# A change to a kernel

A Trainium2 kernel in Tile for eight cores. Each change is traced through the code before it is run; then its result is given, and at the end why.

## The inputs

From the reference program:

~~~python
D_MODEL = 1024
BATCH = 1
SEQ = 512
DEPTH = 1
A_HEADS = 16
A_HEAD_DIM = 64
A_WIDTH = A_HEADS * A_HEAD_DIM
DILATED_PATTERNS = ((128, 1), (512, 4), (2048, 16))
N_BUCKETS = 32
MAX_EXACT = N_BUCKETS // 2
MAX_DISTANCE = 2048
M_HEADS = 4
M_WIDTH = 2 * D_MODEL
M_HEAD_DIM = M_WIDTH // M_HEADS
CONV_K = 4
QKV_BLOCK = 4
CHUNK = 64
EPS = 1e-6
N_IN = 4 * A_WIDTH + 3 * M_WIDTH + 2 * D_MODEL
SPLIT_POINTS = (A_WIDTH, 2 * A_WIDTH, 3 * A_WIDTH, 4 * A_WIDTH, 4 * A_WIDTH + M_WIDTH, 4 * A_WIDTH + 2 * M_WIDTH, 4 * A_WIDTH + 3 * M_WIDTH)
kernel_name = 'hybrid_dilated_attn_mlstm_gated'
_first_inputs = setup_float32
_narrow_inputs = setup_float32
~~~

The reference program's inputs, by name, type and shape, before any split over the cores:

~~~text
x: bfloat16 [1, 512, 1024]
norm_in_g: bfloat16 [1, 1024]
w_in: bfloat16 [1, 1024, 12288]
gate_b: bfloat16 [1, 2048]
conv_w: bfloat16 [1, 4, 2048]
conv_b: bfloat16 [1, 2048]
wq_m: bfloat16 [1, 512, 4, 4]
wk_m: bfloat16 [1, 512, 4, 4]
wv_m: bfloat16 [1, 512, 4, 4]
w_if: bfloat16 [1, 6144, 8]
b_if: bfloat16 [1, 8]
head_norm_g: bfloat16 [1, 2048]
skip_m: bfloat16 [1, 2048]
w_pa: bfloat16 [1, 1024, 1024]
w_pb: bfloat16 [1, 2048, 1024]
w_out: bfloat16 [1, 1024, 1024]
rel_bias: bfloat16 [32, 16]
norm_out_g: bfloat16 [1024]
~~~

## The kernel

This version passes the check below. Parts that the changes do not touch are left out, as marked.

~~~python
import math
import numpy as np
import ml_dtypes
from concourse import mybir
import concourse.bass as bass
from concourse.libnrt import PhysicalAddress, get_dma_mask_from_physical, logical_to_physical_core_id
BF = mybir.dt.bfloat16
F32 = mybir.dt.float32
ACTF = mybir.ActivationFunctionType
ALU = mybir.AluOpType
AX = mybir.AxisListType
GROUPS = [list(range(8))]
EPS = 1e-6
HD = ("core_a", "core_b")
ALL = ("core_a", "core_b", "hbm")
SET_LN = "natural_log_exp_and_others"
def input_shard_spec():
    return {
        "conv_w": (None, None, HD),
        "conv_b": (None, HD),
        "head_norm_g": (None, HD),
        "skip_m": (None, HD),
        "wq_m": (None, HD, None, None),
        "wk_m": (None, HD, None, None),
        "wv_m": (None, HD, None, None),
        "gate_b": (None, ALL),
    }
def _bucket(d):
    if d < 16:
        return d
    v = np.float32(np.log(np.float32(d) / np.float32(16.0)))
    v = np.float32(np.float32(v / np.float32(math.log(2048 / 16))) * np.float32(16.0))
    return min(16 + int(v), 31)
def _consts():
# ... lines 35 to 56 left out
    for c in range(8):
# ... lines 58 to 73 left out
        for r in range(8):
            for lo in range(2):
                pc[c, r * 16 + 8 * lo + hd, 128:256] = 1
                pc[c, r * 16 + 8 * lo + 4 + hd, 256:384] = 1
    return oh.astype(bf), im.astype(bf), pc.reshape(1024, 384).astype(bf)
def kernel(tc, ins, outs):
    nc = tc.nc
# ... lines 81 to 84 left out
    bt_d = nc.dram_tensor("bias_row", [2, 640], F32)
    x_in = ins["x"]
    wv_ = ins["w_in"][0].rearrange("(k p) n -> p k n", p=128)
    with tc.sbuf_pool(name="sb", bufs=1) as sb, tc.sbuf_pool(name="wk", bufs=2) as wk, \
            tc.psum_pool(name="ps", bufs=7) as psp, tc.psum_pool(name="pa", bufs=1) as pap, \
            tc.manual_schedule():
        def ps(shape=(128, 512), dt=F32, name="psb"):
            return psp.tile(list(shape), dt, name=name, tag="ps")
        xs = sb.tile([128, 4, 1024], BF, name="xs")
        xv = x_in[0].rearrange("(a p) d -> p a d", p=128)
        im = sb.tile([128, 517], BF, name="im")
        sv = sb.tile([38, 128], BF, name="sv")
        nc.scalar.preload_act_table_set(SET_LN)
        idn = sb.tile([128, 128], BF, name="idn")
        for t in range(4):
            nc.sync.dma_start(out=xs[:, t, :], in_=xv[:, t, :])
        nc.scalar.dma_start(out=idn[:], in_=im_d[:, 0:128])
        nc.scalar.dma_start(out=sv[0:8, :], in_=ins["norm_in_g"][0].rearrange("(a b) -> a b", b=128))
        ident = idn[:]
        mask4 = im[:, 128:256]
        ones = im[:, 256:384]
        aident = im[:, 384:512]
        pid_g = nc.gpsimd.partition_id()
        h_g = pid_g % 2
        pid_s = nc.sync.partition_id()
        hd_s = pid_s // 2
        oth_s = hd_s * 4 + 1 - pid_s
        zr = sb.tile([128, 512], F32, name="zr")
        kT = sb.tile([128, 512], BF, name="kT")
        va_t = sb.tile([128, 4, 128], BF, name="va_t")
        nc.gpsimd.memset(zr[:], 0.0)
        wifc = sb.tile([128, 6, 8], BF, name="wifc")
        for i in range(3):
            nc.gpsimd.dma_start(out=wifc[:, 2 * i:2 * i + 2], in_=ins["w_if"][0, bass.ds(pid_g * 256 + i * 2048, 256), :].rearrange("(c p) n -> p c n", c=2))
        bifc = sb.tile([128, 8], BF, name="bifc")
        nc.gpsimd.dma_start(out=bifc[:], in_=ins["b_if"][0].partition_broadcast(128))
        nc.gpsimd.dma_start(out=im[:], in_=im_d[:, :])
        pc = sb.tile([128, 384], BF, name="pc")
        nc.gpsimd.dma_start(out=pc[:], in_=pc_d[bass.ds(pid_g * 128, 128), :])
        oh = sb.tile([34, 640], BF, name="oh")
        nc.gpsimd.dma_start(out=oh[:], in_=oh_d[:, :])
        rb = sb.tile([34, 2], BF, name="rb")
# ... lines 127 to 131 left out
        w_a = sb.tile([128, 8, 768], BF, name="w_a", tag="big_a")
        w_xm = w_a[:, :, 0:256]
        w_at = w_a[:, :, 256:768].rearrange("p k (i n) -> p k i n", i=4)
        w_g = sb.tile([128, 8, 256], BF, name="w_g")
# ... lines 136 to 139 left out
        w_oz = sb.tile([128, 2, 8, 512], BF, name="w_oz", tag="big_oz")
        w_o = w_oz[:, 0]
        w_z = w_oz[:, 1]
        def load_oz(a, base, which):
            nc.sync.dma_start(out=w_oz[:, a, :, 256 * which:256 * which + 256], in_=wv_[:, :, bass.ds((pid_s, oth_s)[which] * 256 + base, 256)])
# ... lines 145 to 149 left out
        compc = sb.tile([128, 3, 6, 4], BF, name="compc")
# ... lines 151 to 154 left out
        xmr = sb.tile([128, 2, 516], BF, name="xmr")
        xcr = sb.tile([128, 2, 512], BF, name="xcr")
        gall = sb.tile([128, 512], BF, name="gall")
        gr = sb.tile([128, 8, 2, 64], BF, name="gr")
        yar = sb.tile([128, 8, 64], BF, name="yar")
        ymr = sb.tile([128, 8, 4, 32], BF, name="ymr")
        fall = sb.tile([128, 8, 512], BF, name="fall")
        def pair_send(cc, sem, dst, src):
            for arm in tc.SwitchCoreId([mybir.EngineType.Pool], n=128):
                me = int(arm) % 128
                to = logical_to_physical_core_id(arm.logical ^ 1, arm.node_id_4, trn_type="TRN2")
                pa_ = PhysicalAddress.from_phys(to, node_id=arm.node_id_4)
                mask = get_dma_mask_from_physical(me, to)
                assert mask == 0xFFFF
                cc.remote_dma(dst, src, remote_sem=sem, pid=pa_.pnc, routing_id=pa_.rid, dma_engine_mask=mask)
            cc.wait_inc(sem, 16, acquire=[dst])
        flat = lambda t: t[:].rearrange("p a f -> p (a f)")
        pid_v = nc.vector.partition_id()
        h_v = pid_v % 2
        hd_v = pid_v // 2
        eps_t = sb.tile([128, 1], F32, name="eps_t")
        nc.vector.memset(eps_t[:], EPS)
        one1 = sb.tile([1, 1], F32, name="one1")
        nc.vector.memset(one1[:], 1.0)
        xm = sb.tile([128, 2, 516], BF, name="xm")
        nc.vector.memset(xm[:, :, 0:4], 0.0)
        wz = sb.tile([128, 512], BF, name="wz")
        nc.vector.memset(wz[:], 0.0)
        nc.vector.memset(fall[:], 0.0)
        with tc.collective(replica_groups=GROUPS, shared_outs=[xmr[:], xcr[:], gall[:], gr[:], yar[:], ymr[:], fall[:]], sems=7) as cc:
            sm = cc.sems
            pxm = [ps(name="xmp") for _ in range(2)]
            def keep_warm(n, w=512):
                for _ in range(n):
                    nc.tensor.matmul(pxm[1][:, 0:w], lhsT=wz[:, 0:128], rhs=wz[:, 0:w], start=True, stop=True)
            ss = sb.tile([128, 4], F32, name="ss")
            rx = sb.tile([128, 4], F32, name="rx")
            dr = sb.tile([128, 4, 128], BF, name="dr")
            svt = sb.tile([128, 28], F32, name="svt")
            def xt_mm(p, k, ts):
                for t in ts:
                    nc.tensor.matmul(p[:, 128 * t:128 * t + 128], lhsT=xs[:, t, 128 * k:128 * k + 128], rhs=ident, start=True, stop=True)
            pk = {k: ps(name="xtp") for k in range(5)}
            pk[5] = pap.tile([128, 512], F32, name="xty", tag="yT")
            def rms_dve(t):
                junk = wk.tile([128, 1024], BF, name="junk", tag="sbt")
                nc.vector.tensor_tensor_reduce(out=junk[:], in0=xs[:, t, :], in1=xs[:, t, :], scale=1.0, scalar=0.0, op0=ALU.mult, op1=ALU.add, accum_out=ss[:, t:t + 1])
            def rms_act(t):
                junk = wk.tile([128, 1024], BF, name="junk", tag="sbt")
                nc.scalar.activation(out=junk[:], in_=xs[:, t, :], func=ACTF.Square, accum_out=ss[:, t:t + 1])
# ... lines 205 to 222 left out
            xT = sb.tile([128, 8, 512], BF, name="xT")
            def xt_evac(p, k):
                if k % 2 == 1:
                    nc.vector.tensor_scalar(out=xT[:, k, :], in0=p[:], scalar1=gin(k), scalar2=None, op0=ALU.mult)
                else:
                    nc.scalar.activation(out=xT[:, k, :], in_=p[:], func=ACTF.Copy, scale=gin(k))
# ... lines 229 to 231 left out
            def xt_late(k):
                p = ps(name="xtp")
                xt_mm(p, k, range(4))
                xt_evac(p, k)
            def xm_both(k):
                xm_mm(0, k)
                xm_mm(1, k)
# ... lines 239 to 241 left out
            xTo = sb.tile([128, 8, 256], BF, name="xTo", tag="xTo")
# ... lines 243 to 248 left out
            for q in range(2):
                nc.vector.tensor_scalar(out=dr[:, q, :], in0=ident, scalar1=rx[:, q:q + 1], scalar2=None, op0=ALU.mult)
                nc.scalar.activation(out=dr[:, 2 + q, :], in_=ident, func=ACTF.Copy, scale=rx[:, 2 + q:3 + q])
            xm_both(4)
            xm_both(5)
            rxp = ps(name="rxp")
            for t in range(4):
                nc.tensor.matmul(rxp[:, 128 * t:128 * t + 128], lhsT=ones, rhs=dr[:, t, :], start=True, stop=True)
            svq = ps([128, 28], name="svq")
            nc.tensor.matmul(svq[:], lhsT=sv[:], rhs=perm, start=True, stop=True)
            xm_both(6)
            xm_both(7)
            nc.vector.tensor_copy(svt[:, 8:28], svq[:, 8:28])
            rxb = sb.tile([128, 512], BF, name="rxb")
            nc.scalar.activation(out=rxb[:], in_=rxp[:], func=ACTF.Copy)
            nc.scalar.preload_act_table(ACTF.Silu)
            cdg = sb.tile([128, 2, 4, 128], BF, name="cdg", tag="cdg")
            for c in range(2):
                for tap in range(4):
                    nc.vector.tensor_scalar(out=cdg[:, c, tap, :], in0=ident, scalar1=cw(tap, c), scalar2=None, op0=ALU.mult)
            nc.vector.tensor_tensor(out=xm[:, 0, 4:516], in0=pxm[0][:], in1=rxb[:], op=ALU.mult)
            ev_xm = nc.vector.tensor_tensor(out=xm[:, 1, 4:516], in0=pxm[1][:], in1=rxb[:], op=ALU.mult)
            rxo = sb.tile([128, 256], BF, name="rxo")
            nc.vector.tensor_copy(rxo[:], rxb[:, bass.ds(h_v, 256, step=2)])
            DEP = mybir.DependencyInfo(mybir.DependencyClass.Sync, mybir.DependencyReason.DATA)
            def load_at(i):
                return nc.sync.dma_start(out=w_at[:, :, i, :], in_=wv_[:, :, bass.ds(pid_s * 128 + 1024 * i, 128)])
            def after(d_, i_):
                tc.add_manual_dep(d_.ins, i_.ins.name, DEP, reason="paces the weight stream behind the exchanges")
            after(load_at(1), ev_xm)
            pair_send(cc, sm[0], flat(xmr), flat(xm))
            tho = sb.tile([128, 4, 256], BF, name="tho")
            szm = sb.tile([128, 4, 256], BF, name="szm")
            def own_mm(w, c2):
                p = ps()
                for c in range(2):
                    for k in range(8):
                        nc.tensor.matmul(p[:, 256 * c:256 * c + 256], lhsT=w[:, k, 128 * (2 * c2 + c):128 * (2 * c2 + c) + 128], rhs=xTo[:, k, :], start=(k == 0), stop=(k == 7))
                return p
            def own_act(p, dst, fn, sc, c2):
                pv = p[:].rearrange("p (a b) -> p a b", a=2)
                nc.vector.tensor_tensor(out=pv, in0=pv, in1=rxo[:].unsqueeze(1).to_broadcast([128, 2, 256]), op=ALU.mult)
                return nc.scalar.activation(out=dst[:, 2 * c2:2 * c2 + 2, :], in_=pv, func=fn, scale=sc)
            bp0 = ps([2, 512], name="bp0")
            nc.tensor.matmul(bp0[:], lhsT=rb[:], rhs=oh[:, 0:512], start=True, stop=True)
            bp1 = ps([2, 128], name="bp1")
            nc.tensor.matmul(bp1[:], lhsT=rb[:], rhs=oh[:, 512:640], start=True, stop=True)
            brow = sb.tile([2, 640], F32, name="brow", tag="dd")
            nc.scalar.activation(out=brow[:, 0:512], in_=bp0[:], func=ACTF.Copy)
            nc.scalar.activation(out=brow[:, 512:640], in_=bp1[:], func=ACTF.Copy)
            nc.gpsimd.dma_start(out=bt_d[:, :], in_=brow[:])
            p_o = own_mm(w_o, 0)
            comp = sb.tile([128, 3, 4, 4], BF, name="comp")
            nc.vector.tensor_copy(compc[:, :, 4:6, :], compc[:, :, 0:2, :])
            nc.vector.tensor_copy(comp[:], compc[:, :, bass.ds(h_v * 2, 4), :])
            wexp = sb.tile([128, 6, 4, 8], BF, name="wexp")
            nc.vector.tensor_tensor(out=wexp[:], in0=wifc[:].unsqueeze(2).to_broadcast([128, 6, 4, 8]), in1=im[:, 512:516].unsqueeze(1).unsqueeze(3).to_broadcast([128, 6, 4, 8]), op=ALU.mult)
            wkx = sb.tile([128, 4, 4, 4], BF, name="wkx")
            nc.vector.tensor_tensor(out=wkx[:], in0=comp[:, 1].unsqueeze(2).to_broadcast([128, 4, 4, 4]), in1=im[:, 512:516].unsqueeze(1).unsqueeze(3).to_broadcast([128, 4, 4, 4]), op=ALU.mult)
            nlo = sb.tile([128, 1], F32, name="nlo")
            nc.vector.tensor_copy(nlo[:], im[:, 516:517])
            own_act(p_o, tho, ACTF.Tanh, 0.5, 0)
            wep = ps([128, 256], name="wep")
            nc.tensor.matmul(wep[:, 0:192], lhsT=mask4, rhs=wexp[:].rearrange("p a o n -> p (a o n)"), start=True, stop=True)
            nc.tensor.matmul(wep[:, 192:256], lhsT=mask4, rhs=wkx[:].rearrange("p a o n -> p (a o n)"), start=True, stop=True)
            wtmp = sb.tile([128, 3, 8, 8], F32, name="wtmp")
            for i in range(3):
                nc.vector.tensor_tensor(out=wtmp[:, i], in0=wep[:, 64 * i:64 * i + 64].rearrange("p (q n) -> p q n", n=8), in1=comp[:, i, 0:2].rearrange("p c o -> p (c o)").unsqueeze(2).to_broadcast([128, 8, 8]), op=ALU.mult)
            wpr = sb.tile([128, 3, 2, 8], F32, name="wpr")
            nc.vector.tensor_reduce(out=wpr[:].rearrange("p i c n -> p (i c) n"), in_=wtmp[:].rearrange("p i (c o) n -> p (i c) n o", c=2), axis=AX.X, op=ALU.add)
            wgc = sb.tile([128, 2, 2, 2, 8], BF, name="wgc")
            dup = lambda t: t.unsqueeze(2).to_broadcast([128, 2, 2, 8])
            nc.vector.tensor_tensor(out=wgc[:, 0], in0=dup(wpr[:, 0]), in1=dup(wpr[:, 1]), op=ALU.add)
            nc.vector.tensor_copy(wgc[:, 1], dup(wpr[:, 2]))
            mq4 = sb.tile([128, 4, 4, 4], F32, name="mq4")
            nc.vector.tensor_tensor(out=mq4[:], in0=wep[:, 192:256].rearrange("p (c j o) -> p c j o", c=4, j=4), in1=comp[:, 0].unsqueeze(2).to_broadcast([128, 4, 4, 4]), op=ALU.mult)
            mqf = sb.tile([128, 4, 4], F32, name="mqf")
            nc.vector.tensor_reduce(out=mqf[:].rearrange("p c j -> p (c j)"), in_=mq4[:].rearrange("p c j o -> p (c j) o"), axis=AX.X, op=ALU.add)
            mqk = sb.tile([128, 4, 4], BF, name="mqk")
            nc.vector.tensor_copy(mqk[:], mqf[:])
            bd = sb.tile([128, 2, 4, 32, 4], BF, name="bd")
            bdm = lambda i, c: bd[:, i, c].rearrange("p g o -> p (g o)")
            def bd_build(i, w):
                for c in range(4):
                    nc.gpsimd.tensor_tensor(out=bd[:, i, c], in0=mask4.rearrange("p (g o) -> p g o", o=4), in1=w[:, c].unsqueeze(1).to_broadcast([128, 32, 4]), op=ALU.mult)
            bd_build(1, comp[:, 2])
            xc = sb.tile([128, 2, 512], BF, name="xc")
            for c in range(2):
                p = ps()
                for tap in range(4):
                    nc.tensor.matmul(p[:], lhsT=cdg[:, c, tap, :], rhs=xm[:, c, 1 + tap:513 + tap], start=(tap == 0), stop=(tap == 3))
                ev = nc.scalar.activation(out=xc[:, c, :], in_=p[:], func=ACTF.Silu, bias=cb(c))
                if c == 0:
                    after(load_at(0), ev)
            pair_send(cc, sm[1], flat(xcr), flat(xc))
            gp = ps([16, 512], name="gp")
            for c in range(2):
                nc.tensor.matmul(gp[:], lhsT=wgc[:, 1, c].rearrange("p a n -> p (a n)"), rhs=xm[:, c, 4:516], start=(c == 0), stop=False)
            for c in range(2):
                nc.tensor.matmul(gp[:], lhsT=wgc[:, 0, c].rearrange("p a n -> p (a n)"), rhs=xc[:, c, :], start=False, stop=(c == 1))
            ghi = sb.tile([16, 512], BF, name="ghi")
            gl = sb.tile([16, 512], BF, name="gl")
            nc.vector.tensor_copy(ghi[:], gp[:])
            nc.vector.scalar_tensor_tensor(out=gl[:], in0=ghi[:], scalar=nlo[0:16, :], in1=gp[:], op0=ALU.mult, op1=ALU.add)
            inc = cc.remote_dma_broadcast_einops(gall[:], gl[:], remote_sem=sm[2], repeat="R p f -> S (R p) f")
            cc.wait_inc(sm[2], inc, acquire=[gall[:]])
            mb = sb.tile([128, 2, 512], F32, name="mb")
            bta = bt_d[:, :]
            nc.gpsimd.dma_start(out=mb[:], in_=bass.AP(bta.tensor, 1, [[1, 128], [640, 2], [1, 512]]))
            bd_build(0, mqk)
            biff = sb.tile([128, 2], F32, name="biff")
            nc.vector.tensor_copy(biff[:], bifc[:, bass.ds(hd_v, 2, step=4)])
            nbf = sb.tile([128, 1], F32, name="nbf")
            nc.vector.tensor_scalar(out=nbf[:], in0=biff[:, 1:2], scalar1=-1.0, scalar2=None, op0=ALU.mult)
            ngb = sb.tile([128, 2], F32, name="ngb")
            nc.vector.tensor_scalar(out=ngb[:], in0=svt[:, 26:28], scalar1=-1.0, scalar2=None, op0=ALU.mult)
            xco = sb.tile([128, 4, 256], BF, name="xco")
            nc.vector.tensor_copy(xco[:, 0:2, :], xc[:, :, bass.ds(h_v, 256, step=2)])
            ev_o = own_act(own_mm(w_o, 1), tho, ACTF.Tanh, 0.5, 1)
            nc.scalar.preload_act_table_set(SET_LN)
            nc.vector.tensor_copy(xco[:, 2:4, :], xcr[:, :, bass.ds(h_v, 256, step=2)])
            pairm = sb.tile([128, 128], F32, name="pairm")
            for i in range(2):
                nc.vector.tensor_tensor(out=pairm[:, 64 * i:64 * i + 64], in0=ident[:, 0:64], in1=ident[:, 64:128], op=ALU.add)
            w_pa = sb.tile([128, 8, 1024], BF, name="w_pa")
            w_pb0 = sb.tile([128, 8, 1024], BF, name="w_pb0")
            w_pb1 = sb.tile([128, 8, 1024], BF, name="w_pb1", tag="big_oz")
            wpbv = ins["w_pb"][0].rearrange("(k p) n -> p k n", p=128)
            wpav = ins["w_pa"][0].rearrange("(k p) n -> p k n", p=128)
            wouv = ins["w_out"][0].rearrange("(k p) n -> p k n", p=128)
            after(load_at(2), ev_o)
            load_at(3)
            nc.sync.dma_start(out=w_g[:], in_=wv_[:, :, bass.ds(pid_s * 256 + 10240, 256)])
            for i in range(4):
                nc.sync.dma_start(out=w_pb0[:, 2 * i:2 * i + 2, :], in_=wpbv[:, 2 * i:2 * i + 2, :])
            for i in range(4):
                nc.sync.dma_start(out=w_pb1[:, 2 * i:2 * i + 2, :], in_=wpbv[:, 8 + 2 * i:10 + 2 * i, :])
            xt = sb.tile([128, 512], BF, name="xt")
            gout = sb.tile([128, 512], BF, name="gout")
            xtok = x_in[0, bass.ds(pid_s * 64, 64), :].rearrange("(i h) d -> h i d", h=2)
            for i in range(4):
                nc.sync.dma_start(out=w_pa[:, 2 * i:2 * i + 2, :], in_=wpav[:, 2 * i:2 * i + 2, :])
            w_out = sb.tile([128, 8, 1024], BF, name="w_out", tag="big_a")
            for half in range(2):
                for h in range(2):
                    nc.sync.dma_start(out=xt[64 * half + 32 * h:64 * half + 32 * h + 32, :], in_=xtok[h, :, 512 * half:512 * half + 512])
                nc.sync.dma_start(out=gout[64 * half:64 * half + 64, :], in_=ins["norm_out_g"][512 * half:512 * half + 512].partition_broadcast(64))
            zc = sb.tile([128, 2, 512], BF, name="zc")
            sgm = sb.tile([128, 2, 512], F32, name="sgm", tag="t_c")
            def sigmoid_act(dst, src, tmp, nbias=0.0):
                nc.scalar.activation(out=tmp, in_=src, func=ACTF.Exp, scale=-1.0, bias=nbias)
                nc.scalar.activation(out=tmp, in_=tmp, func=ACTF.Ln, bias=1.0)
                nc.scalar.activation(out=dst, in_=tmp, func=ACTF.Exp, scale=-1.0)
            def z_proj(c2):
                p = own_mm(w_z, c2)
                nc.vector.tensor_tensor(out=zc[:, c2].rearrange("p (a b) -> p a b", a=2), in0=p[:].rearrange("p (a b) -> p a b", a=2), in1=rxo[:].unsqueeze(1).to_broadcast([128, 2, 256]), op=ALU.mult)
            def z_gate(c2):
                sv_ = szm[:, 2 * c2:2 * c2 + 2, :].rearrange("p a b -> p (a b)")
                sigmoid_act(sv_, zc[:, c2], sgm[:, c2])
                nc.gpsimd.tensor_tensor(out=sv_, in0=sv_, in1=zc[:, c2], op=ALU.mult)
            z_proj(0)
            z_gate(0)
# ... lines 411 to 414 left out
            lx = sb.tile([128, 512], F32, name="lx", tag="t_a")
            mn = sb.tile([128, 512], F32, name="mn", tag="t_b")
# ... lines 417 to 421 left out
            Fc = sb.tile([128, 512], F32, name="Fc")
            nc.vector.tensor_tensor_scan(out=Fc[:], data0=mn[:], data1=lx[:], initial=0.0, op0=ALU.add, op1=ALU.subtract)
            av = sb.tile([128, 512], F32, name="av")
            nc.vector.scalar_tensor_tensor(out=av[:], in0=pi[:], scalar=biff[:, 0:1], in1=Fc[:], op0=ALU.add, op1=ALU.subtract)
            Mc = sb.tile([128, 512], F32, name="Mc")
            nc.vector.tensor_tensor_scan(out=Mc[:], data0=av[:], data1=zr[:], initial=0.0, op0=ALU.max, op1=ALU.max)
            z_gate(1)
            ab = sb.tile([128, 4, 256], BF, name="ab")
            bb = sb.tile([128, 4, 256], BF, name="bb")
# ... lines 431 to 436 left out
            qTm = sb.tile([128, 4, 256], BF, name="qTm")
            vm = sb.tile([128, 4, 512], BF, name="vm")
            xcs = lambda c, t: (xc[:, c] if c < 2 else xcr[:, c - 2])[:, 128 * t:128 * t + 128]
            xms = lambda c, t: xm[:, c, 4 + 128 * t:132 + 128 * t] if c < 2 else xmr[:, c - 2, 4 + 128 * t:132 + 128 * t]
            def v_proj(t, dve):
                p = ps()
                for c in range(4):
                    nc.tensor.matmul(p[:, 128 * c:128 * c + 128], lhsT=xms(c, t), rhs=bdm(1, c), start=True, stop=True)
                if dve:
                    nc.vector.tensor_copy(vm[:, t, :], p[:])
                else:
                    nc.scalar.activation(out=vm[:, t, :], in_=p[:], func=ACTF.Copy)
# ... lines 449 to 453 left out
            v_proj(0, False)
            v_proj(1, False)
            def rev(a):
                b = a.rearrange("p (a b) -> p a b", b=128)
                d = [list(z) for z in b.ap]
                return bass.AP(b.tensor, b.offset + 127 * d[2][0], [d[0], d[1], [-d[2][0], 128]])
            acp = ps([128, 4], name="acp")
            for t in range(4):
                nc.tensor.matmul(acp[:, t:t + 1], lhsT=av[0:1, 128 * t:128 * t + 128], rhs=one1[:], start=True, stop=True)
            qT = sb.tile([128, 512], BF, name="qT")
            pq = ps()
            for k in range(8):
                nc.tensor.matmul(pq[:], lhsT=w_at[:, k, 0, :], rhs=xT[:, k, :], start=(k == 0), stop=(k == 7))
            ac = sb.tile([128, 4], F32, name="ac")
            Mo = sb.tile([128, 256], F32, name="Mo")
            em2 = sb.tile([128, 256], F32, name="em2")
            nc.vector.tensor_copy(Mo[:], Mc[:, bass.ds(h_v, 256, step=2)])
            nc.vector.tensor_copy(ac[:], acp[:])
            off = [0, 256, 448, 576]
            dd = sb.tile([128, 640], F32, name="dd", tag="dd")
            for t in range(4):
                n = 256 - 64 * t
                nc.vector.tensor_scalar(out=dd[:, off[t]:off[t] + n], in0=Mo[:, 64 * t:256], scalar1=ac[:, t:t + 1], scalar2=0.0, op0=ALU.subtract, op1=ALU.max)
            ee = sb.tile([128, 640], BF, name="ee")
            nc.scalar.activation(out=ee[:], in_=dd[:], func=ACTF.Exp, scale=-1.0)
            nc.vector.tensor_tensor(out=kT[:], in0=pkk[:], in1=rxb[:], op=ALU.mult)
            nc.vector.scalar_tensor_tensor(out=qT[:].rearrange("p (a b) -> p a b", a=4), in0=rev(pq[:]), scalar=0.125, in1=rev(rxb[:]), op0=ALU.mult, op1=ALU.mult)
            for t in range(4):
                nc.vector.tensor_tensor(out=ee[:, off[t]:off[t] + 64], in0=ee[:, off[t]:off[t] + 64], in1=cmask, op=ALU.mult)
            nc.vector.tensor_tensor(out=em2[:], in0=Mo[:], in1=Fc[:, bass.ds(h_v, 256, step=2)], op=ALU.add)
            nc.scalar.activation(out=em2[:], in_=em2[:], func=ACTF.Exp, scale=-2.0)
            v_proj(2, False)
            v_proj(3, False)
            def att_exp(ti, sc):
                nk = 128 * (ti + 1)
                for a in range(2):
                    sbt, mx = sc[a]
                    pe = wk.tile([128, 128 * (ti + 1)], BF, name="pe%d" % ti)
                    nc.scalar.activation(out=pe[:, 0:nk], in_=sbt[:, 0:nk], func=ACTF.Exp, scale=-1.0, bias=mx[:, 0:1], accum_out=mx[:, 1:2])
                    sc[a] = (pe, mx)
            def att(ti, dve_only=False):
                nk = 128 * (ti + 1)
                sc = []
                for a in range(2):
                    p = ps()
                    nc.tensor.matmul(p[:, 0:nk], lhsT=qT[64 * a:64 * a + 64, 128 * ti:128 * ti + 128], rhs=kT[64 * a:64 * a + 64, 0:nk], start=True, stop=True)
                    sbt = wk.tile([128, 512], F32, name="sbt", tag="sbt")
                    mx = wk.tile([128, 4], F32, name="mx", bufs=8)
                    nc.vector.tensor_tensor_reduce(out=sbt[:, 0:nk], in0=p[:, 0:nk], in1=mb[:, a, 384 - 128 * ti:512], scale=-1.0, scalar=3.0e38, op0=ALU.add, op1=ALU.min, accum_out=mx[:, 0:1])
                    sc.append((sbt, mx))
                if not dve_only:
                    att_exp(ti, sc)
                return sc
            def attd(sc):
                for a in range(2):
                    pe, mx = sc[a]
                    nc.vector.reciprocal(mx[:, 2:3], mx[:, 1:2])
                    dg = wk.tile([128, 128], BF, name="dg", bufs=8)
                    nc.gpsimd.tensor_scalar(out=dg[:], in0=aident, scalar1=mx[:, 2:3], scalar2=None, op0=ALU.mult)
                    sc[a] = (pe, dg)
            def att2(ti, sc):
                nk = 128 * (ti + 1)
                for a in range(2):
                    pe, dg = sc[a]
                    p2 = ps()
                    for st in range(ti + 1):
                        nc.tensor.matmul(p2[:, 128 * st:128 * st + 128], lhsT=pe[:, 128 * st:128 * st + 128], rhs=dg[:], start=True, stop=True)
                    ptt = wk.tile([128, 512], BF, name="ptt", bufs=4)
                    nc.scalar.activation(out=ptt[:, 0:nk], in_=p2[:, 0:nk], func=ACTF.Copy)
                    sc[a] = ptt
            def att3(ti, sc):
                for st in range(ti + 1):
                    for a in range(2):
                        nc.tensor.matmul(yT[64 * a:64 * a + 64, 128 * ti:128 * ti + 128], lhsT=va_t[:, st, 64 * a:64 * a + 64], rhs=sc[a][:, 128 * st:128 * st + 128], start=(st == 0), stop=(st == ti))
            s0 = att(0)
            pt = sb.tile([128, 640], BF, name="pt")
            for t in range(4):
                n = 256 - 64 * t
                p = ps()
                for c in range(4):
                    nc.tensor.matmul(p[:, 0:n], lhsT=xcs(c, t), rhs=qTm[:, c, 64 * t:256], start=(c == 0), stop=(c == 3))
                nc.vector.scalar_tensor_tensor(out=pt[:, off[t]:off[t] + n], in0=p[:, 0:n], scalar=1.0 / math.sqrt(512.0), in1=ee[:, off[t]:off[t] + n], op0=ALU.mult, op1=ALU.mult)
            s1 = att(1)
            dn = ps([128, 256], name="dn")
            for t in range(4):
                n = 256 - 64 * t
                nc.tensor.matmul(dn[:, 64 * t:256], lhsT=ones, rhs=pt[:, off[t]:off[t] + n], start=(t == 0), stop=(t == 3), skip_group_check=True)
            d2 = sb.tile([128, 256], F32, name="d2")
            nc.scalar.activation(out=d2[:], in_=dn[:], func=ACTF.Square)
            uu = sb.tile([128, 2, 4, 256], BF, name="uu", tag="xTo")
            for c in range(4):
                p = ps([128, 256], name="nm")
                for t in range(4):
                    n = 256 - 64 * t
                    nc.tensor.matmul(p[:, 64 * t:256], lhsT=vm[:, t, 128 * c:128 * c + 128], rhs=pt[:, off[t]:off[t] + n], start=(t == 0), stop=(t == 3), skip_group_check=True)
                nc.vector.scalar_tensor_tensor(out=uu[:, 0, c, :], in0=tho[:, c, :], scalar=1.0, in1=p[:], op0=ALU.add, op1=ALU.mult)
                nc.scalar.activation(out=uu[:, 1, c, :], in_=uu[:, 0, c, :], func=ACTF.Square)
            nc.vector.tensor_tensor(out=d2[:], in0=d2[:], in1=em2[:], op=ALU.max)
            nc.vector.tensor_scalar(out=d2[:], in0=d2[:], scalar1=4.0 * EPS, scalar2=2.0 ** 60, op0=ALU.mult, op1=ALU.min)
            s2 = att(2, dve_only=True)
            pz = ps(name="pz")
            for k in range(8):
                nc.tensor.matmul(pz[:], lhsT=w_at[:, k, 3, :], rhs=xT[:, k, :], start=(k == 0), stop=(k == 7))
            st0 = ps([128, 512], name="st0")
            for a in range(2):
                for c in range(4):
                    nc.tensor.matmul(st0[:, 256 * a:256 * a + 256], lhsT=ones, rhs=uu[:, a, c, :], start=(c == 0), stop=(c == 3))
            mu = sb.tile([128, 256], F32, name="mu")
            mub = sb.tile([128, 256], BF, name="mub")
            va = sb.tile([128, 256], F32, name="va")
            rsd = sb.tile([128, 256], BF, name="rsd")
            ysd = sb.tile([128, 8, 4, 32], BF, name="ysd")
            w1 = sb.tile([128, 4, 256], BF, name="w1", tag="cdg")
            bc = lambda t: t[:].unsqueeze(1).to_broadcast([128, 4, 256])
            nc.scalar.activation(out=mu[:], in_=st0[:, 0:256], func=ACTF.Square, scale=1.0 / 512)
            nc.vector.scalar_tensor_tensor(out=va[:], in0=st0[:, 256:512], scalar=1.0 / 512, in1=d2[:], op0=ALU.mult, op1=ALU.add)
            nc.vector.tensor_tensor(out=va[:], in0=va[:], in1=mu[:], op=ALU.subtract)
            nc.vector.tensor_scalar(out=va[:], in0=va[:], scalar1=2.0 ** -60, scalar2=2.0 ** 60, op0=ALU.max, op1=ALU.min)
            nc.scalar.activation(out=va[:], in_=va[:], func=ACTF.Ln)
            nc.scalar.activation(out=rsd[:], in_=va[:], func=ACTF.Exp, scale=-0.5)
            nc.vector.tensor_scalar(out=mub[:], in0=st0[:, 0:256], scalar1=1.0 / 512, scalar2=None, op0=ALU.mult)
            nc.vector.tensor_tensor(out=w1[:], in0=uu[:, 0], in1=bc(mub), op=ALU.subtract)
            nc.vector.tensor_tensor(out=w1[:], in0=w1[:], in1=ab[:], op=ALU.mult)
            nc.vector.tensor_tensor(out=w1[:], in0=w1[:], in1=bc(rsd), op=ALU.mult)
            ev_y = nc.vector.tensor_tensor(out=ysd[:].rearrange("p s c i -> p c s i"), in0=w1[:].rearrange("p c (s i) -> p c s i", s=8), in1=bb[:].rearrange("p c (s i) -> p c s i", s=8), op=ALU.add)
            inc = cc.remote_dma_broadcast_einops(ymr[:].rearrange("p r c t -> p r (c t)"), ysd[:].rearrange("p r c t -> p r (c t)"), remote_sem=sm[5], rearrange="R p S f -> S p R f")
            cc.wait_inc(sm[5], inc, acquire=[ymr[:]])
            for i in range(4):
                d_ = nc.sync.dma_start(out=w_out[:, 2 * i:2 * i + 2, :], in_=wouv[:, 2 * i:2 * i + 2, :])
            pg = [ps(name="pg") for _ in range(2)]
            def g_mm(c):
                for k in range(8):
                    nc.tensor.matmul(pg[c][:], lhsT=w_g[:, k, 128 * c:128 * c + 128], rhs=xT[:, k, :], start=(k == 0), stop=(k == 7))
            att_exp(2, s2)
            attd(s0)
            attd(s1)
            attd(s2)
            nc.vector.tensor_tensor(out=zc[:, 0], in0=pz[:], in1=rxb[:], op=ALU.mult)
            p = ps()
            for t in range(4):
                for k in range(8):
                    nc.tensor.matmul(p[:, 128 * t:128 * t + 128], lhsT=xT[:, k, 128 * t:128 * t + 128], rhs=w_at[:, k, 2, :], start=(k == 0), stop=(k == 7))
            nc.vector.tensor_tensor(out=va_t[:], in0=p[:].rearrange("p (t c) -> p t c", c=128), in1=rx[:].unsqueeze(2).to_broadcast([128, 4, 128]), op=ALU.mult)
            s3 = att(3)
            attd(s3)
            yT = pap.tile([128, 512], F32, name="yT", tag="yT")
            sz = sb.tile([128, 512], BF, name="sz")
            g_mm(0)
            att2(0, s0)
            att2(1, s1)
            sigmoid_act(sz[:], zc[:, 0], sgm[:, 0])
            nc.vector.tensor_tensor(out=sz[:], in0=sz[:], in1=zc[:, 0], op=ALU.mult)
            att2(2, s2)
            g_mm(1)
            att2(3, s3)
            for ti, sc in enumerate((s0, s1, s2, s3)):
                att3(ti, sc)
            ysa = sb.tile([128, 8, 64], BF, name="ysa")
            for h in range(2):
                nc.vector.tensor_tensor(out=ysa[:, :, 32 * h:32 * h + 32], in0=yT[:].rearrange("p (s i h) -> p h s i", s=8, h=2)[:, h], in1=sz[:].rearrange("p (s i h) -> p h s i", s=8, h=2)[:, h], op=ALU.mult)
            inc = cc.remote_dma_broadcast_einops(yar[:], ysa[:], remote_sem=sm[4], rearrange="R p S f -> S p R f")
            cc.wait_inc(sm[4], inc, acquire=[yar[:]])
            gsd = sb.tile([128, 8, 2, 64], BF, name="gsd")
            for c in range(2):
                nc.vector.tensor_tensor(out=pg[c][:], in0=pg[c][:], in1=rxb[:], op=ALU.mult)
            for c in range(2):
                nc.scalar.activation(out=sgm[:, c], in_=pg[c][:], func=ACTF.Exp, scale=-1.0, bias=ngb[:, c:c + 1])
                nc.scalar.activation(out=sgm[:, c], in_=sgm[:, c], func=ACTF.Ln, bias=1.0)
                nc.scalar.activation(out=gsd[:, :, c, :].rearrange("p s (h i) -> p s i h", h=2), in_=sgm[:, c].rearrange("p (s i h) -> p s i h", s=8, h=2), func=ACTF.Exp, scale=-1.0)
            inc = cc.remote_dma_broadcast_einops(gr[:].rearrange("p r c t -> p r (c t)"), gsd[:].rearrange("p r c t -> p r (c t)"), remote_sem=sm[3], rearrange="R p S f -> S p R f")
            cc.wait_inc(sm[3], inc, acquire=[gr[:]])
            pm = ps(name="pm")
            def pm_mm(js):
                for j in js:
                    for k in range(16):
                        hd, et = k // 4, k % 4
                        b0 = ymr[:, 2 * hd, et, :]
                        d = [list(z) for z in b0.ap]
                        rhs = bass.AP(b0.tensor, b0.offset, [d[0], [128 + 32 * ((et + 2) % 4 - et), 2], d[1]])
                        nc.tensor.matmul(pm[:, 64 * j:64 * j + 64], lhsT=(w_pb0, w_pb1)[k // 8][:, k % 8, 128 * j:128 * j + 128], rhs=rhs, start=(k == 0), stop=(k == 15))
            grv = gr[:].rearrange("p r c t -> p (r c) t")
            pm_mm(range(0, 8))
            mg2 = sb.tile([128, 8, 64], F32, name="mg2", tag="t_a")
# ... lines 637 to 641 left out
            mg1 = sb.tile([128, 8, 64], F32, name="mg1", tag="t_b")
            mgs = [sb.tile([128, 4, 64], BF, name="mg%d" % j) for j in range(2)]
# ... lines 644 to 651 left out
            hh = sb.tile([128, 512], F32, name="hh", tag="t_c")
            nc.vector.tensor_tensor(out=hh[:], in0=po[:], in1=xt[:], op=ALU.add)
            hj = sb.tile([128, 512], BF, name="hj")
            so = sb.tile([128, 1], F32, name="so")
# ... lines 656 to 658 left out
            ro = sb.tile([128, 2], F32, name="ro")
            nc.scalar.activation(out=ro[:, 0:1], in_=pso[:], func=ACTF.Ln, scale=1.0 / 1024, bias=eps_t[:])
            nc.scalar.activation(out=ro[:, 1:2], in_=ro[:, 0:1], func=ACTF.Exp, scale=-0.5)
            fin = sb.tile([128, 512], BF, name="fin")
# ... lines 663 to 679 left out
~~~

## The check

Each version is built for the chip and then run in the instruction-level simulator with its race detector on. The run must end, and the outputs must be finite and agree with the reference within bounds. A version can fail by a data race, a semaphore race, a deadlock, NaN or inf, wrong values, a read of memory that it has not written, or a refusal by the build. The simulator fills memory that was never written with NaN and refuses most reads of bytes that still belong to an earlier tile. Tile gives a tile its slot at its first write; tiles of one tag take their slots in the order in which the code first writes them, while other ready work may be reordered; a deadlock over slots is found when the kernel is built.

## Change 1, to the kernel above

~~~diff
--- before.py
+++ after.py
@@ -90,7 +90,7 @@
             tc.manual_schedule():
         def ps(shape=(128, 512), dt=F32, name="psb"):
             return psp.tile(list(shape), dt, name=name, tag="ps")
-        xs = sb.tile([128, 4, 1024], BF, name="xs")
+        xs = sb.tile([128, 4, 1024], BF, name="xs", tag="xs")
         xv = x_in[0].rearrange("(a p) d -> p a d", p=128)
         im = sb.tile([128, 517], BF, name="im")
         sv = sb.tile([38, 128], BF, name="sv")
@@ -275,7 +275,8 @@
                 return nc.sync.dma_start(out=w_at[:, :, i, :], in_=wv_[:, :, bass.ds(pid_s * 128 + 1024 * i, 128)])
             def after(d_, i_):
                 tc.add_manual_dep(d_.ins, i_.ins.name, DEP, reason="paces the weight stream behind the exchanges")
-            after(load_at(1), ev_xm)
+            load_at(1)
+            after(load_at(0), ev_xm)
             pair_send(cc, sm[0], flat(xmr), flat(xm))
             tho = sb.tile([128, 4, 256], BF, name="tho")
             szm = sb.tile([128, 4, 256], BF, name="szm")
@@ -339,7 +340,7 @@
                     nc.tensor.matmul(p[:], lhsT=cdg[:, c, tap, :], rhs=xm[:, c, 1 + tap:513 + tap], start=(tap == 0), stop=(tap == 3))
                 ev = nc.scalar.activation(out=xc[:, c, :], in_=p[:], func=ACTF.Silu, bias=cb(c))
                 if c == 0:
-                    after(load_at(0), ev)
+                    after(load_at(2), ev)
             pair_send(cc, sm[1], flat(xcr), flat(xc))
             gp = ps([16, 512], name="gp")
             for c in range(2):
@@ -376,8 +377,7 @@
             wpbv = ins["w_pb"][0].rearrange("(k p) n -> p k n", p=128)
             wpav = ins["w_pa"][0].rearrange("(k p) n -> p k n", p=128)
             wouv = ins["w_out"][0].rearrange("(k p) n -> p k n", p=128)
-            after(load_at(2), ev_o)
-            load_at(3)
+            after(load_at(3), ev_o)
             nc.sync.dma_start(out=w_g[:], in_=wv_[:, :, bass.ds(pid_s * 256 + 10240, 256)])
             for i in range(4):
                 nc.sync.dma_start(out=w_pb0[:, 2 * i:2 * i + 2, :], in_=wpbv[:, 2 * i:2 * i + 2, :])
@@ -480,8 +480,6 @@
             nc.vector.scalar_tensor_tensor(out=qT[:].rearrange("p (a b) -> p a b", a=4), in0=rev(pq[:]), scalar=0.125, in1=rev(rxb[:]), op0=ALU.mult, op1=ALU.mult)
             for t in range(4):
                 nc.vector.tensor_tensor(out=ee[:, off[t]:off[t] + 64], in0=ee[:, off[t]:off[t] + 64], in1=cmask, op=ALU.mult)
-            nc.vector.tensor_tensor(out=em2[:], in0=Mo[:], in1=Fc[:, bass.ds(h_v, 256, step=2)], op=ALU.add)
-            nc.scalar.activation(out=em2[:], in_=em2[:], func=ACTF.Exp, scale=-2.0)
             v_proj(2, False)
             v_proj(3, False)
             def att_exp(ti, sc):
@@ -491,26 +489,31 @@
                     pe = wk.tile([128, 128 * (ti + 1)], BF, name="pe%d" % ti)
                     nc.scalar.activation(out=pe[:, 0:nk], in_=sbt[:, 0:nk], func=ACTF.Exp, scale=-1.0, bias=mx[:, 0:1], accum_out=mx[:, 1:2])
                     sc[a] = (pe, mx)
-            def att(ti, dve_only=False):
+            def att(ti):
                 nk = 128 * (ti + 1)
                 sc = []
                 for a in range(2):
                     p = ps()
                     nc.tensor.matmul(p[:, 0:nk], lhsT=qT[64 * a:64 * a + 64, 128 * ti:128 * ti + 128], rhs=kT[64 * a:64 * a + 64, 0:nk], start=True, stop=True)
-                    sbt = wk.tile([128, 512], F32, name="sbt", tag="sbt")
+                    sc.append(p)
+                return sc
+            sbts = sb.tile([128, 4, 512], F32, name="sbts", tag="xs")
+            def att_ttr(ti, sc):
+                nk = 128 * (ti + 1)
+                for a in range(2):
+                    p = sc[a]
+                    sbt = sbts[:, (2 * ti + a) % 4]
                     mx = wk.tile([128, 4], F32, name="mx", bufs=8)
                     nc.vector.tensor_tensor_reduce(out=sbt[:, 0:nk], in0=p[:, 0:nk], in1=mb[:, a, 384 - 128 * ti:512], scale=-1.0, scalar=3.0e38, op0=ALU.add, op1=ALU.min, accum_out=mx[:, 0:1])
-                    sc.append((sbt, mx))
-                if not dve_only:
-                    att_exp(ti, sc)
-                return sc
+                    sc[a] = (sbt, mx)
             def attd(sc):
                 for a in range(2):
                     pe, mx = sc[a]
                     nc.vector.reciprocal(mx[:, 2:3], mx[:, 1:2])
                     dg = wk.tile([128, 128], BF, name="dg", bufs=8)
-                    nc.gpsimd.tensor_scalar(out=dg[:], in0=aident, scalar1=mx[:, 2:3], scalar2=None, op0=ALU.mult)
+                    ev = nc.gpsimd.tensor_scalar(out=dg[:], in0=aident, scalar1=mx[:, 2:3], scalar2=None, op0=ALU.mult)
                     sc[a] = (pe, dg)
+                return ev
             def att2(ti, sc):
                 nk = 128 * (ti + 1)
                 for a in range(2):
@@ -526,6 +529,8 @@
                     for a in range(2):
                         nc.tensor.matmul(yT[64 * a:64 * a + 64, 128 * ti:128 * ti + 128], lhsT=va_t[:, st, 64 * a:64 * a + 64], rhs=sc[a][:, 128 * st:128 * st + 128], start=(st == 0), stop=(st == ti))
             s0 = att(0)
+            att_ttr(0, s0)
+            att_exp(0, s0)
             pt = sb.tile([128, 640], BF, name="pt")
             for t in range(4):
                 n = 256 - 64 * t
@@ -533,7 +538,11 @@
                 for c in range(4):
                     nc.tensor.matmul(p[:, 0:n], lhsT=xcs(c, t), rhs=qTm[:, c, 64 * t:256], start=(c == 0), stop=(c == 3))
                 nc.vector.scalar_tensor_tensor(out=pt[:, off[t]:off[t] + n], in0=p[:, 0:n], scalar=1.0 / math.sqrt(512.0), in1=ee[:, off[t]:off[t] + n], op0=ALU.mult, op1=ALU.mult)
+            nc.vector.tensor_tensor(out=em2[:], in0=Mo[:], in1=Fc[:, bass.ds(h_v, 256, step=2)], op=ALU.add)
+            nc.scalar.activation(out=em2[:], in_=em2[:], func=ACTF.Exp, scale=-2.0)
             s1 = att(1)
+            att_ttr(1, s1)
+            att_exp(1, s1)
             dn = ps([128, 256], name="dn")
             for t in range(4):
                 n = 256 - 64 * t
@@ -550,14 +559,26 @@
                 nc.scalar.activation(out=uu[:, 1, c, :], in_=uu[:, 0, c, :], func=ACTF.Square)
             nc.vector.tensor_tensor(out=d2[:], in0=d2[:], in1=em2[:], op=ALU.max)
             nc.vector.tensor_scalar(out=d2[:], in0=d2[:], scalar1=4.0 * EPS, scalar2=2.0 ** 60, op0=ALU.mult, op1=ALU.min)
-            s2 = att(2, dve_only=True)
-            pz = ps(name="pz")
-            for k in range(8):
-                nc.tensor.matmul(pz[:], lhsT=w_at[:, k, 3, :], rhs=xT[:, k, :], start=(k == 0), stop=(k == 7))
+            attd(s0)
+            attd(s1)
+            s2 = att(2)
+            att_ttr(2, s2)
+            att_exp(2, s2)
+            pva = ps()
+            def va_mm(ts):
+                for t in ts:
+                    for k in range(8):
+                        nc.tensor.matmul(pva[:, 128 * t:128 * t + 128], lhsT=xT[:, k, 128 * t:128 * t + 128], rhs=w_at[:, k, 2, :], start=(k == 0), stop=(k == 7))
+            va_mm((0, 1))
             st0 = ps([128, 512], name="st0")
             for a in range(2):
                 for c in range(4):
                     nc.tensor.matmul(st0[:, 256 * a:256 * a + 256], lhsT=ones, rhs=uu[:, a, c, :], start=(c == 0), stop=(c == 3))
+            va_mm((2, 3))
+            pz = ps(name="pz")
+            for k in range(8):
+                nc.tensor.matmul(pz[:], lhsT=w_at[:, k, 3, :], rhs=xT[:, k, :], start=(k == 0), stop=(k == 7))
+            s3 = att(3)
             mu = sb.tile([128, 256], F32, name="mu")
             mub = sb.tile([128, 256], BF, name="mub")
             va = sb.tile([128, 256], F32, name="va")
@@ -578,34 +599,32 @@
             ev_y = nc.vector.tensor_tensor(out=ysd[:].rearrange("p s c i -> p c s i"), in0=w1[:].rearrange("p c (s i) -> p c s i", s=8), in1=bb[:].rearrange("p c (s i) -> p c s i", s=8), op=ALU.add)
             inc = cc.remote_dma_broadcast_einops(ymr[:].rearrange("p r c t -> p r (c t)"), ysd[:].rearrange("p r c t -> p r (c t)"), remote_sem=sm[5], rearrange="R p S f -> S p R f")
             cc.wait_inc(sm[5], inc, acquire=[ymr[:]])
-            for i in range(4):
-                d_ = nc.sync.dma_start(out=w_out[:, 2 * i:2 * i + 2, :], in_=wouv[:, 2 * i:2 * i + 2, :])
             pg = [ps(name="pg") for _ in range(2)]
             def g_mm(c):
                 for k in range(8):
                     nc.tensor.matmul(pg[c][:], lhsT=w_g[:, k, 128 * c:128 * c + 128], rhs=xT[:, k, :], start=(k == 0), stop=(k == 7))
-            att_exp(2, s2)
-            attd(s0)
-            attd(s1)
-            attd(s2)
+            ev_d = attd(s2)
+            for i in range(4):
+                d_ = nc.sync.dma_start(out=w_out[:, 2 * i:2 * i + 2, :], in_=wouv[:, 2 * i:2 * i + 2, :])
+                if i == 1:
+                    after(d_, ev_d)
+            att_ttr(3, s3)
+            nc.vector.tensor_tensor(out=va_t[:], in0=pva[:].rearrange("p (t c) -> p t c", c=128), in1=rx[:].unsqueeze(2).to_broadcast([128, 4, 128]), op=ALU.mult)
             nc.vector.tensor_tensor(out=zc[:, 0], in0=pz[:], in1=rxb[:], op=ALU.mult)
-            p = ps()
-            for t in range(4):
-                for k in range(8):
-                    nc.tensor.matmul(p[:, 128 * t:128 * t + 128], lhsT=xT[:, k, 128 * t:128 * t + 128], rhs=w_at[:, k, 2, :], start=(k == 0), stop=(k == 7))
-            nc.vector.tensor_tensor(out=va_t[:], in0=p[:].rearrange("p (t c) -> p t c", c=128), in1=rx[:].unsqueeze(2).to_broadcast([128, 4, 128]), op=ALU.mult)
-            s3 = att(3)
-            attd(s3)
             yT = pap.tile([128, 512], F32, name="yT", tag="yT")
             sz = sb.tile([128, 512], BF, name="sz")
             g_mm(0)
             att2(0, s0)
             att2(1, s1)
+            att_exp(3, s3)
+            attd(s3)
+            att2(2, s2)
+            nc.vector.tensor_tensor(out=pg[0][:], in0=pg[0][:], in1=rxb[:], op=ALU.mult)
             sigmoid_act(sz[:], zc[:, 0], sgm[:, 0])
             nc.vector.tensor_tensor(out=sz[:], in0=sz[:], in1=zc[:, 0], op=ALU.mult)
-            att2(2, s2)
             g_mm(1)
             att2(3, s3)
+            nc.vector.tensor_tensor(out=pg[1][:], in0=pg[1][:], in1=rxb[:], op=ALU.mult)
             for ti, sc in enumerate((s0, s1, s2, s3)):
                 att3(ti, sc)
             ysa = sb.tile([128, 8, 64], BF, name="ysa")
@@ -614,8 +633,6 @@
             inc = cc.remote_dma_broadcast_einops(yar[:], ysa[:], remote_sem=sm[4], rearrange="R p S f -> S p R f")
             cc.wait_inc(sm[4], inc, acquire=[yar[:]])
             gsd = sb.tile([128, 8, 2, 64], BF, name="gsd")
-            for c in range(2):
-                nc.vector.tensor_tensor(out=pg[c][:], in0=pg[c][:], in1=rxb[:], op=ALU.mult)
             for c in range(2):
                 nc.scalar.activation(out=sgm[:, c], in_=pg[c][:], func=ACTF.Exp, scale=-1.0, bias=ngb[:, c:c + 1])
                 nc.scalar.activation(out=sgm[:, c], in_=sgm[:, c], func=ACTF.Ln, bias=1.0)
~~~

### Trace

1. Hunks in order.
 - `xs` gets `tag="xs"`.
 - `load_at(1)` loses its pacing edge; `load_at(0)` now waits on `ev_xm`.
 - `load_at(2)` waits on the first conv `ev`, and `load_at(3)` on `ev_o`. All are slices of `w_a`.
 - `em2` add and Exp move from before `v_proj(2)` to after the `pt` loop.
 - `att` is split: matmuls in `att`, reduce in `att_ttr`. `sbts` [128,4,512] F32 shares tag "xs". `attd` returns its last instruction.
 - `att_ttr`/`att_exp` calls appear after `s0` and `s1`.
 - After `d2`: `attd(s0)`, `attd(s1)`, s2, `pva` in two halves around `st0`, then `pz` and s3.
 - `w_out` loads move behind `attd(s2)`, with an edge to `ev_d` at i=1.
 - `att_exp(3)`, `attd(s3)` and `att2(2)` are reordered; the `pg` multiplies move earlier.

2. Tag "xs". `xs` takes 4*1024*2 = 8192 bytes per partition and `sbts` takes 4*512*4 = 8192, so the slot does not grow. The wk tag "sbt" keeps `junk` at 2048 bytes, the size of the old F32 `sbt`. Can `att_ttr(0)` overwrite `xs` while it is needed? The printed readers are `rms_dve`, `rms_act` and `xt_mm`, all feeding `xT` before the projections. The residual uses a separate `xt` from `xtok`. Tile makes the first `sbts` write wait for those readers. Lines 205-222 and the tail are partly left out; nothing printed there names `xs`.

3. Slices of `sbts`, index `(2*ti + a) % 4`: ti=0 gives 0,1; ti=1 gives 2,3; ti=2 gives 0,1; ti=3 gives 2,3. `att_ttr(2)` rewrites 0,1 after `att_exp(0, s0)` read them earlier in the code, and `att_ttr(3)` rewrites 2,3 after `att_exp(1, s1)`. Each write-after-read is a tracked dependency on one tile. Each `att_exp` reads `0:nk` and the matching `att_ttr` wrote `0:nk`, for nk = 128, 256, 384, 512. No unwritten byte is read. `sbts[:, n]` is a [128,512] view, so `sbt[:, 0:nk]` has the old shape and dtype. The reduce still takes one PSUM input (`p`) and one SBUF input (`mb`), within the Trainium skill's PSUM limit of one PSUM tensor input per VectorE instruction.

4. Contents of the `sc` lists. `att` leaves `[p, p]`; `att_ttr` makes `(sbt, mx)`; `att_exp` makes `(pe, mx)`; `attd` makes `(pe, dg)`; `att2` makes `ptt`.
 - s0 and s1: att, ttr, exp, attd, att2.
 - s2: att, ttr, exp, then `ev_d = attd(s2)`, then `att2(2, s2)`.
 - s3: `att(3)`, `att_ttr(3, s3)`, `att_exp(3, s3)`, `attd(s3)`, `att2(3, s3)`.
 Every stage meets the tuple it unpacks. `mx` and `dg` have 8 buffers for 8 tiles; each `pe%d` has 2 for 2.

5. Weight loads. Readers: `pq` uses slice 0, `pkk` is left out, `va_mm` uses slice 2, `pz` uses slice 3. All four slices are still written: 1 and 0 after `ev_xm` in the code, 2 in the conv loop at c=0, 3 after `ev_o`. Could a sync wait starve its own producer? `ev_xm` needs `pxm` and `rxb`; the conv `ev` needs `cdg` and `xm`; `ev_o` needs `w_o`. None needs a w_at slice queued behind the wait. Without its edge `load_at(1)` merely starts sooner, into columns that nothing earlier reads.

6. `w_out` shares "big_a" with `w_a`. All printed w_at matmuls (`pq`, `va_mm`, `pz`) now precede its DMAs. The i=1 load waits for `ev_d`, a GpSimd multiply needing `mx` from `att_exp(2)`. None of that needs `w_out` or a later sync DMA, so no cycle arises.

7. `em2`. The add reads `Mo` and `Fc`, both untagged and still live. Exp finishes before `d2 = max(d2, em2)`, its only printed reader. The value is unchanged.

8. PSUM "ps", 7 slots, across the new overlap. After `att_ttr(2)` the s2 tiles are free. Live afterwards: `pva`, `st0`, `pz` and two s3 tiles, 5 in all. Readers on VectorE: `st0` by `va` and `mub`; then `att_ttr(3)` frees s3, `va_t` frees `pva`, `zc` frees `pz`. None waits for anything TensorE issues after `att(3)`, so `g_mm(0)` gets its slot.

9. Accumulation in `pva`. t=0 and t=1 complete their k=0..7 groups, then `st0` runs in another tile, then t=2 and t=3. Per the Trainium skill's PSUM page, `first_mm` clears written-bits over the bank but keeps the data. Groups in disjoint columns are each finished before the next start, so the sums survive. `st0` is a separate live tile and therefore a separate bank.

10. `ptt` needs the longest look: 4 buffers but 8 tiles, and `att3` follows every `att2`. ScalarE order is now: copies of s0, copies of s1, `att_exp(3)`, copies of s2, the sigmoid, copies of s3. The s2 copies must wait until `att3(0)` has read the s0 tiles. Can TensorE reach `att3(0)`? Its order is `g_mm(0)`, att2(0), att2(1), att2(2), `g_mm(1)`, att2(3), att3(0). att2(3) needs `pe3` and its `dg`. `att_exp(3, s3)` stands ahead of the blocked copies, and its input `att_ttr(3)` is ahead on VectorE. The reciprocals of `attd(s3)` stand ahead of `sz`, so the `dg` multiplies on GpSimd can run.

11. Slots during that wait: `pg[0]`, `pg[1]`, two p2 tiles of s2 and two of s3, six of seven; `pva`, `pz`, `st0` and s3's scores are already released. VectorE may stall on `sz` behind the sigmoid, with the `pg[1]` multiply behind it, but att3(0) needs only the s0 `ptt`, `va_t` (written before) and `yT`. It runs, frees two `ptt`, the s2 copies go, att3(1) frees two more, and then the sigmoid and the s3 copies follow. The chain completes. Had `att_exp(3)` stood after the s2 copies, it would close into a cycle; it does not.

12. `pg` multiplies. The `pg[0]` multiply follows `g_mm(0)`, and `pg[1]`'s follows `g_mm(1)`. Each is done once, since the old loop was removed. The Exp into `sgm[:, c]` reads them afterwards, and the sigmoid's use of `sgm[:, 0]` ends earlier on the same tile, tracked. `zc[:, 0]` is written after `z_gate(0)` read it.

13. Cross-core exchange. The order of the ymr, yar and gr sends and their waits is unchanged. `attd(s0)` and `attd(s1)` put GpSimd work before the ymr send, fed only by local Exp results that are earlier on ScalarE. No core's `ysd` needs another core's later send.

14. Weighing. No shape, dtype or space changes adversely, every moved read keeps its writer ahead of it, and slots peak at six in the delicate window. The riskiest new access is the s2 `ptt` copy with `sz` behind it, closed by `att_exp(3, s3)` and `attd(s3)` standing before `att2(2, s2)`. Next is the `sbts` reuse of `xs`, closed by tile release. The forecast is a pass, the residue being the left-out lines.

Verdict before the run: it passes the check (chance of passing: 89 in 100).

### Result

The version passed the check.

## Why change 1 passed

A near version was refused by the build:

~~~text
AssertionError: In a pool, same tags must have the same bufs, align_bytes and offset, but bufs 4 != 2 or align_bytes 32 != 32 or offset None != None for sbt
~~~

From that version to this one:

~~~diff
--- before.py
+++ after.py
@@ -91,5 +91,5 @@
         def ps(shape=(128, 512), dt=F32, name="psb"):
             return psp.tile(list(shape), dt, name=name, tag="ps")
-        xs = sb.tile([128, 4, 1024], BF, name="xs")
+        xs = sb.tile([128, 4, 1024], BF, name="xs", tag="xs")
         xv = x_in[0].rearrange("(a p) d -> p a d", p=128)
         im = sb.tile([128, 517], BF, name="im")
@@ -498,9 +498,10 @@
                     sc.append(p)
                 return sc
+            sbts = sb.tile([128, 4, 512], F32, name="sbts", tag="xs")
             def att_ttr(ti, sc):
                 nk = 128 * (ti + 1)
                 for a in range(2):
                     p = sc[a]
-                    sbt = wk.tile([128, 512], F32, name="sbt", tag="sbt", bufs=4)
+                    sbt = sbts[:, (2 * ti + a) % 4]
                     mx = wk.tile([128, 4], F32, name="mx", bufs=8)
                     nc.vector.tensor_tensor_reduce(out=sbt[:, 0:nk], in0=p[:, 0:nk], in1=mb[:, a, 384 - 128 * ti:512], scale=-1.0, scalar=3.0e38, op0=ALU.add, op1=ALU.min, accum_out=mx[:, 0:1])
~~~

The change splits scoring into `att`, `att_ttr` and `att_exp`, and the scores move to four buffers. The near version got them by `sbt = wk.tile([128, 512], F32, name="sbt", tag="sbt", bufs=4)`. In pool `wk`, opened with `bufs=2`, `junk` in `rms_dve` and `rms_act` already carries `tag="sbt"` with no bufs of its own. The message states the rule: same tags in a pool must have the same bufs; "bufs 4 != 2 ... for sbt".

The passing version asks `wk` for no such tile. `sbt = sbts[:, (2 * ti + a) % 4]` cuts four slices from one tile in `sb`, and `tag="xs"` puts it in the slot of `xs`: 4·1024·2 = 8192 bytes against 4·512·4 = 8192. Both take the pool's `bufs=1`, so the tags agree. The first write waits for the readers of `xs`; slices 0,1 return for ti=2 after `att_exp(0, s0)`, and 2,3 for ti=3 after `att_exp(1, s1)`.

The other tight place is `ptt` with `bufs=4` for eight tiles. `att_exp(3, s3)` and `attd(s3)` stand before `att2(2, s2)`, so the copies that wait for `att3` do not hold back the inputs of `att2(3, s3)`. A reversed order is not run.

On a chip. No chip run of this version is shown, and a pass in the simulator leaves that open.

The trace in hindsight. The forecast was right. Steps 2 and 3 decided it: they add up the shared slot (8192 bytes each), note that "sbt" is left to `junk`, and order the four slices. Step 10 closed the `ptt` wait, and step 11's six of seven PSUM slots recounts: two `pg`, two p2 of s2, two of s3. One detail of step 2 is false: `rms_dve` and `rms_act` read `xs` into `junk` and `ss`, not into `xT`; only `xt_mm` feeds `xT`. The conclusion stands, since the first write of `sbts` waits for every reader of `xs`. Step 2 leaned on left-out lines for the readers of `xs`, and step 5 for `pkk`; the simulator pass settles both for the checker. The trace did not name the bufs rule, which this version meets: the two tiles of tag "xs" both take the pool's `bufs=1`.

To carry over. When a change deepens a tile's buffering under an existing tag, find every other tile of that tag in the pool and compare bufs. When it instead borrows a dead tile's tag, check the size and the last reader.
